# A change to a kernel

A Trainium2 kernel in Tile. Each change is traced through the code before it is run; then its result is given, and at the end why.

## The inputs

From the reference program:

~~~python
D_MODEL = 1024
BATCH = 1
SEQ = 256
DEPTH = 1
DEC_BATCH = 1
DEC_SEQ = 2048
PAST_LEN = 128
GRID_W = 64
WIN_ROWS = 8
WIN_COLS = 16
NA_HEADS = 8
NA_HEAD_DIM = D_MODEL // 16
NA_WIDTH = NA_HEADS * NA_HEAD_DIM
F_GROUPS = 8
F_GROUP_DIM = D_MODEL // 16
F_WIDTH = F_GROUPS * F_GROUP_DIM
MIX_WIDTH = NA_WIDTH + F_WIDTH
IN_WIDTH = 4 * NA_WIDTH + 2 * F_WIDTH
Q_BLOCK_COLS = 16
N_COL_BLOCKS = GRID_W // Q_BLOCK_COLS
K_SLAB_COLS = 2 * Q_BLOCK_COLS
RMS_EPS = 1e-6
NEG_INF = -1e30
kernel_name = 'hybrid_na_fourier_encoder'
_drawn_inputs = setup_inputs
def setup_inputs(seed: int = 0) -> dict:
    key = jax.random.key(seed)
    ks = jax.random.split(key, 12)
    f32 = jnp.float32
    nrm = lambda k, shp: jax.random.normal(k, shp, f32)
    return {
        'x_prompt': nrm(ks[0], (BATCH, SEQ, D_MODEL)),
        'x_sample': nrm(ks[1], (DEC_BATCH, DEC_SEQ, D_MODEL)),
        'w_in': nrm(ks[2], (DEPTH, D_MODEL, IN_WIDTH)) * D_MODEL ** -0.5,
        'rpb': nrm(ks[3], (DEPTH, NA_HEADS, 2 * WIN_ROWS - 1, 2 * WIN_COLS - 1)) * 0.5,
        'w_fourier': nrm(ks[4], (DEPTH, F_WIDTH, F_WIDTH)) * F_WIDTH ** -0.5,
        'b_fourier': nrm(ks[5], (DEPTH, F_WIDTH)) * 0.01,
        'g_pre': 1.0 + 0.1 * nrm(ks[6], (DEPTH, D_MODEL)),
        'g_na': 1.0 + 0.1 * nrm(ks[7], (DEPTH, NA_WIDTH)),
        'g_f': 1.0 + 0.1 * nrm(ks[8], (DEPTH, F_WIDTH)),
        'w_out': nrm(ks[9], (DEPTH, MIX_WIDTH, D_MODEL)) * MIX_WIDTH ** -0.5,
        'g_post': 1.0 + 0.1 * nrm(ks[10], (DEPTH, D_MODEL)),
    }
def setup_inputs(seed=0):
    import zlib
    import numpy as np
    out = dict(_drawn_inputs(seed))
    spreads = {}
    factors = {'b_fourier': 7.811}
    for name, (base, spread) in spreads.items():
        noise = np.random.default_rng([zlib.crc32(name.encode()), seed]).standard_normal(out[name].shape)
        drawn = base * np.exp(spread * noise) if base else spread * noise
        out[name] = __import__('jax').numpy.asarray(drawn.astype(out[name].dtype))
    for name, factor in factors.items():
        out[name] = (out[name] * factor).astype(out[name].dtype)
    return out
~~~

## The kernel

This version passes the check below. Parts that the changes do not touch are left out, as marked.

~~~python
from collections import deque
from contextlib import ExitStack
import numpy as np
import concourse.bacc as bacc
import concourse.bass as bass
import concourse.tile as tile
from concourse import mybir
from concourse.bass_utils import run_bass_kernel_spmd
F32 = mybir.dt.float32
F32R = mybir.dt.float32r
AF = mybir.ActivationFunctionType
ALU = mybir.AluOpType
PSUM = bass.MemoryType.PSUM
DRAM = bass.MemoryType.DRAM
TP, TS = 256, 2048
T = TP + TS
D = 1024
KC = 8
NA = 512
EPS = 1e-6
BIG = 1e30
NCOL = 1168
NG = 13
NK = 16
BP = (3, 5)
WP = (7, 9, 11)
HALF = ((0, 28), (4, 8), (12, 16), (20, 24))
KW = (24, 32, 32, 24)
KC0 = (0, 8, 24, 40)
KP0 = (0, 8, 24, 32)
ORD = ((0, 1, 2, 3, 4, 5, 6, 7, 8, 9, 10), (7, 8, 9, 10, 0, 1, 2, 3, 4, 5, 6))
YB = 2
NS = 2
PB = 2
WB = 2
SQ = 288
VB = 3
MAN = {mybir.EngineType.Activation, mybir.EngineType.DVE, mybir.EngineType.Pool, mybir.EngineType.SP}
# ... lines 39 to 156 left out
def pbc(ap, n=128):
    return bass.AP(tensor=ap.tensor, offset=ap.offset, ap=[[0, n]] + [list(d) for d in ap.ap[1:]])
def mm3(nc, out, lh, ll, rh, rl, first, last):
    nc.tensor.matmul(out, lh, rh, start=first, stop=False)
    nc.tensor.matmul(out, lh, rl, start=False, stop=False)
    nc.tensor.matmul(out, ll, rh, start=False, stop=last)
def build(tc, A, O):
# ... lines 164 to 166 left out
    cst = es.enter_context(tc.tile_pool(name="cst", bufs=1))
    dr = es.enter_context(tc.tile_pool(name="dr", bufs=1, space=DRAM))
    qD = dr.tile([4, 128, T], F32, name="qD")
    kD = dr.tile([4, 128, T], F32, name="kD")
    vD = [dr.tile([32, w, 512], F32, name="vD%d" % i) for i, w in enumerate(KW)]
    vP = dr.tile([4, 4, 32, 512], F32, name="vP")
    zD = dr.tile([2, 512, T], F32, name="zD")
    ZD = dr.tile([128, 16, 512], F32, name="ZD")
    uD = dr.tile([TP, 512], F32, name="uD")
    vN, uN = [dr.tile([2, 32, 32, 512], F32, name=n) for n in ("vN", "uN")]
    sD = dr.tile([5, 128, 4, 512], F32, name="sD")
    xD = dr.tile([7, 128, 4, 512], F32, name="xD")
    oD = dr.tile([T, D], F32, name="oD")
    yD = dr.tile([2, 4, 128, T], F32, name="yD")
    woD = dr.tile([2, 2, 4, 128, D], F32, name="woD")
    tD = dr.tile([4, 128, 2, 1520], F32, name="tD")
    ident = cst.tile([128, 128], F32, name="ident")
    ones = cst.tile([128, 1], F32, name="ones")
    nc.vector.memset(ones, 1.0)
    epst = cst.tile([128, 1], F32, name="epst")
    nc.vector.memset(epst, EPS)
    gpre = cst.tile([128, KC], F32, name="gpre")
    gmix = cst.tile([128, KC], F32, name="gmix")
    bfs = cst.tile([128, 4], F32, name="bfs")
    invt = cst.tile([128, 18], F32, name="invt")
    invf = cst.tile([128, 18], F32, name="invf")
    inva = cst.tile([128, 18], F32, name="inva")
    dnyq = cst.tile([128, 2], F32, name="dnyq")
    cm = cst.tile([128, 80], F32, name="cm")[:, :64].rearrange("p (b x) -> p b x", b=2)
    pf = ExitStack()
    gp = es.enter_context(tc.tile_pool(name="gp", bufs=NG))
    ph = ExitStack()
    hp = ph.enter_context(tc.tile_pool(name="hp", bufs=1))
    st = ph.enter_context(tc.tile_pool(name="st", bufs=2))
    ps = es.enter_context(tc.tile_pool(name="ps", bufs=3, space=PSUM))
    mmc = [0]
    def mmt(n):
        x = mmc[0] % 5 > 2
        mmc[0] += 1
        return ps.tile([128, n], F32, tag="t" if x else "a", name="mm", bufs=2 if x else 3)
    onesq = hp.tile([128, 128], F32, name="onesq")
    csm = hp.tile([128, 80], F32, name="csm")
    rmask = hp.tile([128, 16], F32, name="rmask")
    ssq = hp.tile([128, 32], F32, name="ssq")
    nc.gpsimd.memset(onesq, 1.0)
    def gt(shape, dtype, name):
        return gp.tile(shape, dtype, tag="g", name=name)
    def load(shape, src, name):
        t = gt(shape, F32, name)
        nc.sync.dma_start(t, src)
        return t
    US = [128, 2, 512]
    BS = [128, KC, 128]
    W = {"v": [], "u": []}
    wt = []
    wn = [0]
    def k8(dtype, name, shape=(128, 4, 512)):
        return hp.tile(list(shape), dtype, tag="k8", name=name, bufs=NK)
    def chunk():
        if wn[0] % 4 == 0:
            wt.append(k8(F32R, "wc"))
        wn[0] += 1
        return wt[-1][:, (wn[0] - 1) % 4]
    def split_w(m, src, ks=range(2)):
        for k in ks:
            h, l = chunk(), chunk()
            g = gpre[:, len(W[m]):len(W[m]) + 1]
            nc.scalar.activation(h, src[:, k], AF.Copy, scale=g)
            nc.vector.scalar_tensor_tensor(out=l, in0=src[:, k], scalar=g, in1=h.bitcast(F32),
                                           op0=ALU.mult, op1=ALU.subtract)
            W[m].append((h, l))
    def fold_u(raw, t):
        gj = raw.rearrange("p k (g j) -> p k g j", j=64)
        hgs = t.rearrange("p k (h g s) -> p k h g s", h=2, s=32)
        for k in range(2):
            nc.scalar.copy(hgs[:, k, :, :, 0], gj[:, k, :, ::32].rearrange("p g h -> p h g"))
        for h, op in ((0, ALU.add), (1, ALU.subtract)):
            nc.gpsimd.tensor_tensor(out=hgs[:, :, h, :, 1:], in0=gj[:, :, :, 1:32], in1=gj[:, :, :, 63:32:-1], op=op)
    PL = [(None, b) for b in range(2)] + [(s, b) for s in range(NS) for b in range(2)]
    def xsrc(c):
        return A["xt"][c] if c < 2 else A["xs"][c - 2]
    def row_tile(c):
        s, b = PL[c]
        return c if s is None else 2 + 4 * b + s
    def xload(c):
        xs[c] = load(BS, xsrc(c), "xr")
    def x_split(c, ks=slice(0, 8), cast=nc.scalar.copy):
        if c not in xh:
            xh[c] = gt(BS, F32R, "xh"), gt(BS, F32R, "xl")
        h, l = xh[c][0][:, ks], xh[c][1][:, ks]
        if cast:
            cast(h, xs[c][:, ks])
        if cast == nc.vector.tensor_copy:
            return
        nc.vector.tensor_tensor(out=l, in0=xs[c][:, ks], in1=h.bitcast(F32), op=ALU.subtract)
    def rows_load(i):
        xm[i] = k8(F32, "xm", (128, 2, D))
        nc.sync.dma_start(xm[i], A["xm"][2 * i:2 * i + 2].rearrange("t p d -> p t d"))
    def rows_square(i):
        t = xm.pop(i)
        for x in range(2):
            nc.scalar.activation(t[:, x], t[:, x], AF.Square, accum_out=ssq[:, 2 * i + x:2 * i + x + 1])
    def row_scales(c0, n):
        t, y, s = [st.tile([128, 8], F32, tag="r" + x, name="r" + x, bufs=1)[:, :n] for x in "tys"]
        p = ssq[:, c0:c0 + n]
        nc.scalar.activation(t, p, AF.Ln, scale=1.0 / D, bias=epst)
        nc.scalar.activation(y, t, AF.Exp, scale=-0.5)
        nc.vector.tensor_scalar(s, p, -0.5 / D, -0.5 * EPS, ALU.mult, ALU.add)
        nc.vector.tensor_tensor(out=t, in0=y, in1=y, op=ALU.mult)
        nc.vector.tensor_tensor(out=t, in0=t, in1=s, op=ALU.mult)
        nc.vector.scalar_tensor_tensor(out=invt[:, c0:c0 + n], in0=t, scalar=1.5, in1=y, op0=ALU.add, op1=ALU.mult)
    def spread(p, c0, n):
        for x in range(n):
            nc.tensor.matmul(p[:, 128 * x:128 * x + 128], onesq, dg[c0][:, 128 * x:128 * x + 128], start=True, stop=True)
        dg.pop(c0)
    def diag(c0, n):
        dg[c0] = et("dg")
        for x in range(n):
            nc.scalar.activation(dg[c0][:, 128 * x:128 * x + 128], ident, AF.Copy, scale=invt[:, c0 + x:c0 + x + 1])
    ivp, dg = {}, {}
    def diag_group(sg):
        for b in range(2):
            diag(2 + 8 * sg + 4 * b, 4)
    def spread_group(sg):
        ivp[sg] = [ps.tile([128, 512], F32, tag="b", name="iv", bufs=2) for b in range(2)]
        for b in range(2):
            spread(ivp[sg][b], 2 + 8 * sg + 4 * b, 4)
    def p_mm(m, c, kps):
        if (m, c) not in acc:
            acc[m, c] = ps.tile([128, 512], F32, tag="b", name="mm", bufs=2) if (m, c) == ("u", 2) else mmt(512)
        xh_, xl_ = xh[c]
        for kk in range(2 * kps[0], 2 * kps[-1] + 2):
            mm3(nc, acc[m, c], xh_[:, kk], xl_[:, kk], W[m][kk][0], W[m][kk][1], kk == 0, kk == KC - 1)
    def vu_out(m, c):
        s, b = PL[c]
        o = st.tile([128, 512], F32, tag="f", name=m + "o", bufs=3)
# ... lines 303 to 314 left out
    def put_rows(m, sg, b, s, o):
        r = 16 * sg + 4 * s
        nc.sync.dma_start((vN if m == "v" else uN)[b, r:r + 4].rearrange("r c e -> (r c) e"), o)
    VC = ((0, 0, 0, 24, 0), (1, 0, 8, 24, 0), (1, 1, 0, 8, 24), (2, 0, 24, 8, 0), (2, 1, 0, 24, 8), (3, 1, 8, 24, 0))
    def v_copy(i):
        x, b, c0, n, d0 = VC[i]
        nc.sync.dma_start(vD[x][:, d0:d0 + n], vN[b][:, c0:c0 + n])
    uu_ = {}
    def u_load(n2):
        t = uu_[n2] = hp.tile([128, 2, 512], F32R, tag="vw", name="ut", bufs=3)
        for a in range(4):
            nc.sync.dma_start(t[32 * a:32 * a + 32, 1].bitcast(F32), uN[a // 2][:, 16 * (a % 2) + n2])
    def u_split(n2):
        t = uu_[n2]
        nc.scalar.copy(t[:, 0], t[:, 1].bitcast(F32))
        nc.vector.tensor_tensor(out=t[:, 1], in0=t[:, 1].bitcast(F32), in1=t[:, 0].bitcast(F32), op=ALU.subtract)
    def u_stage1(n2):
        t = uu_.pop(n2)
        pz = ps.tile([128, 512], F32, tag="b", name="pz", bufs=2)
        mm3(nc, pz, f1h, f1l, t[:, 0], t[:, 1], True, True)
        z = st.tile([128, 512], F32, tag="f", name="z", bufs=3)
        nc.scalar.copy(z, pz)
        nc.sync.dma_start(ZD[:, n2, :], z)
    nq = {}
    bnew = {}
    f_ = lambda t: t.bitcast(F32)
    def n_load(x):
        if type(x) is tuple:
            nq[x] = k8(F32, "nx")
            nc.sync.dma_start(nq[x], A["xq"][0, x[0], x[1]])
            return
        nx = [k8(F32, "nx") for kh in range(2)]
        for kh in range(2):
            for b in range(2):
                nq[x, kh, b] = nx[kh][:, 2 * b:2 * b + 2]
                nc.sync.dma_start(nq[x, kh, b], A["xq"][1, kh, b][:, 2 * x:2 * x + 2])
    def n_scale(x, kh, b, ks=range(4)):
        v_ = nq[kh, b] if x is None else nq[x, kh, b]
        for k in ks if x is None else range(2):
            kk = 4 * kh + 2 * (x or 0) + k
            nc.vector.scalar_tensor_tensor(out=v_[:, k], in0=v_[:, k], scalar=gpre[:, kk:kk + 1],
                                           in1=ivp[int(x is not None)][b], op0=ALU.mult, op1=ALU.mult)
    def n_put(x, j, kh, b):
        nc.sync.dma_start(xD[j, :, 2 * x:2 * x + 2], nq[x, kh, b])
    def n_diff(x, q):
        n = lambda kh, b: nq[x, kh, b]
        T2 = lambda o, i, j, op: nc.gpsimd.tensor_tensor(out=o, in0=i, in1=j, op=op)
        if q == 0:
            for j, kh, b in ((6, 1, 1), (0, 0, 0), (1, 1, 0)):
                n_put(x, j, kh, b)
            return
        j, o, i0, i1, op = ((4, (1, 1), (1, 1), (0, 1), ALU.subtract), (3, (0, 1), (0, 1), (0, 0), ALU.subtract),
                            (2, (0, 0), (1, 1), (0, 0), ALU.add), (5, (1, 0), (0, 0), (1, 0), ALU.subtract))[q - 1]
        T2(n(*o), n(*i0), n(*i1), op)
        n_put(x, j, *o)
    def n_sum(x):
        if x == 0:
            nq["t3"] = k8(F32, "nt")
        o, i0, i1, op = (("t3", (1, 1), (0, 1), ALU.subtract), ((0, 1), (0, 1), (0, 0), ALU.subtract),
                         ((0, 0), "t3", (0, 0), ALU.add), ((1, 0), (0, 0), (1, 0), ALU.subtract))[x]
        nc.vector.tensor_tensor(out=nq[o], in0=nq[i0], in1=nq[i1], op=op)
    def n_first(j):
        src = nq[((0, 0), (1, 0), (0, 0), (0, 1), "t3", (1, 0), (1, 1))[j]]
        h, l = bnew[0, j] = [k8(F32R, "x" + x) for x in "hl"]
        nc.scalar.copy(h, src)
        nc.vector.tensor_tensor(out=l, in0=src, in1=f_(h), op=ALU.subtract)
    def b_get(j):
        h, l = [k8(F32R, "x" + x) for x in "hl"]
        nc.sync.dma_start(l.bitcast(F32), xD[j])
        bnew[1, j] = h, l
    def b_split(j):
        h, l = bnew[1, j]
        nc.scalar.copy(h, l.bitcast(F32))
        (nc.gpsimd if j in BP else nc.vector).tensor_tensor(out=l, in0=l.bitcast(F32), in1=h.bitcast(F32),
                                                            op=ALU.subtract)
    RV, RU = [], []
    def r_sum(q):
        x, y = divmod(q, 2)
        o, i0, i1, op = ((RV[0], RV[0], RU[0], ALU.subtract), (RU[0], RU[0], RU[1], ALU.add),
                         (RU[1], RU[1], RV[0], ALU.subtract), (RV[1], RV[1], RU[1], ALU.subtract))[x]
        ks = slice(2 * y, 2 * y + 2)
        nc.vector.tensor_tensor(out=o[:, ks], in0=i0[:, ks], in1=i1[:, ks], op=op)
    def r_put(x):
        nc.sync.dma_start(sD[x], (RU[1], RV[0], RU[0], RU[1], RV[1])[x])
    op_ = {}
    def op_load(j):
        if j < 2:
            l = [load(US, A["wv"][j][:, 2 * x:2 * x + 2], "vr") for x in range(2)]
        else:
            l = [gt(US, F32R, "vl") for x in range(2)]
            for x in range(2):
                nc.sync.dma_start(f_(l[x]), sD[(3, 2, 1, 0, 4)[j - 2]][:, 2 * x:2 * x + 2])
        op_[j] = [None, l]
    def op_split(j):
        r = op_[j][1]
        h = op_[j][0] = [gt(US, F32R, "vh"), hp.tile([128, 2, 512], F32R, tag="vw", name="vh", bufs=3)]
        l = op_[j][1] = [gt(US, F32R, "vl") for x in range(2)] if j < 2 else r
        for x in range(2):
# ... lines 413 to 417 left out
            else:
                nc.scalar.copy(h[x], src)
                nc.vector.tensor_tensor(out=l[x], in0=src, in1=f_(h[x]), op=ALU.subtract)
    def et(name):
        return st.tile([128, 512], F32, tag="e", name=name, bufs=6)
    def vu(sg, S, hooks):
        seq = [(j, s) for j in range(3) for s in S]
        for x in range(0, len(S), 2):
            seq += [(j, s) for j in (3, 4, 5) for s in S[x:x + 2]]
        seq += [(6, s) for s in S]
        loads, splits = {2: ({0: (2, 3), 3: (4,), 4: (5,), 6: (6,)}, {2: 2, 4: 3, 6: 4, 8: 5, 10: 6}),
                         4: ({0: (2,), 2: (3,), 6: (4,), 9: (5,), 14: (6,)}, {4: 2, 8: 3, 12: 4, 14: 5, 20: 6})}[len(S)]
        uc, u4 = {}, {}
        for i, (j, s) in enumerate(seq):
# ... lines 432 to 444 left out
            if j == 0:
                uc[s] = et("uc")
                nc.scalar.copy(uc[s], p)
            elif j == 2:
                T2(uc[s], uc[s])
# ... lines 450 to 452 left out
            else:
                o = st.tile([128, 512], F32, tag="f", name="vuo", bufs=3)
# ... lines 455 to 459 left out
    def pair(i):
        return i if i < 8 else 15 - i
    ASRC = ((0, 0), (0, 1), 1, 0, (1, 0), (1, 1), (0, 1))
    def w_load(i):
        wr[i] = [load(BS, A["wz"][2 * pair(i) + x], "wr") for x in range(2)]
    def w_sums(i, last=False):
        h = lambda f, k: wr[i][f][:, 4 * k:4 * k + 4]
        T2 = lambda o, i, j, op: nc.gpsimd.tensor_tensor(out=o, in0=i, in1=j, op=op)
        if last:
            T2(h(0, 1), h(0, 1), wo[i][:, 1], ALU.subtract)
            return
        wo[i] = gt([128, 2, 4, 128], F32, "ws")
        T2(wo[i][:, 0], h(1, 0), h(1, 1), ALU.add)
        T2(wo[i][:, 1], wo[i][:, 0], h(0, 0), ALU.subtract)
        T2(h(1, 0), h(0, 0), h(1, 0), ALU.subtract)
    def a_split(i, j):
# ... lines 476 to 478 left out
        if pair(i) < 6:
            nc.scalar.copy(o[:, 0], src)
            nc.vector.tensor_tensor(out=o[:, 1], in0=src, in1=o[:, 0].bitcast(F32), op=ALU.subtract)
        else:
# ... lines 483 to 489 left out
    def b_raw(b):
        wh, wl = [gt(BS, F32R, "w" + x) for x in "hl"]
        src = wp_[b]
        if b < 12:
            nc.scalar.copy(wh, src)
            (nc.gpsimd if b in WP else nc.vector).tensor_tensor(out=wl, in0=src, in1=wh.bitcast(F32), op=ALU.subtract)
        else:
            nc.scalar.activation(wh, src, AF.Copy, scale=-0.125)
            nc.vector.scalar_tensor_tensor(out=wl, in0=src, scalar=-0.125, in1=wh.bitcast(F32), op0=ALU.mult,
                                           op1=ALU.subtract)
        wb[b] = wh, wl
    mt = []
    def t_load(x):
        mt.append(k8(F32, "mt", (128, 2048)))
        nc.sync.dma_start(mt[0][:, :1520], A["tr"][x])
    def t_mask(x, q):
        t = mt[0][:, :1520].rearrange("p (i x) -> p i x", x=80)
        if q == 0:
            nc.vector.tensor_tensor(out=t, in0=csm.unsqueeze(1).to_broadcast([128, 19, 80]), in1=t, op=ALU.subtract)
        else:
            nc.gpsimd.tensor_tensor(out=t[:, 8:], in0=t[:, 8:],
                                    in1=rmask[:, :11].unsqueeze(2).to_broadcast([128, 11, 80]), op=ALU.add)
    def t_store(x):
        pr, h = divmod(x, 2)
        nc.sync.dma_start(tD[pr][:, h], mt.pop()[:, :1520])
    man = ExitStack()
    man.enter_context(tc.manual_schedule(engines=MAN))
    hot = ps.tile([128, 128], F32, tag="c", name="hot", bufs=1)
    for i in range(9):
        nc.tensor.matmul(hot, onesq, onesq, start=True, stop=True)
    warm = cst.tile([128, 1], F32, name="warm")
    f1 = st.tile([128, 128], F32, name="f1", bufs=1)
    f1h = st.tile([128, 128], F32R, name="f1h", bufs=1)
    f1l = st.tile([128, 128], F32R, name="f1l", bufs=1)
    acc, xs, xh, xm = {}, {}, {}, {}
    raw = {}
    RV.extend(k8(F32, "rv") for x in range(2))
    RU.extend(k8(F32, "ru") for x in range(2))
    part = lambda a, kp: a[:, kp % 2 * 2:kp % 2 * 2 + 2]
    def x_part(c, kp, q=nc.sync):
        if kp == 0:
            xs[c] = gt(BS, F32, "xr")
        ks = slice(2 * kp, 2 * kp + 2)
        q.dma_start(xs[c][:, ks], xsrc(c)[:, ks])
    nc.sync.dma_start(RV[0][:, 0], A["wv"][0][:, 0])
    nc.scalar.dma_start(gpre, A["gpre"])
    x_part(0, 0, nc.scalar)
    nc.scalar.preload_act_table_set("natural_log_exp_and_others")
    nc.scalar.copy(warm, ones)
    nc.sync.dma_start(RV[0][:, 1], A["wv"][0][:, 1])
    x_part(1, 0)
    x_part(2, 0)
    for kp in range(4):
        ks = slice(2 * kp, 2 * kp + 2)
        v = part(RV[kp // 2], kp)
        if kp:
            nc.sync.dma_start(v, part(A["wv"][kp // 2], kp))
            for c in range(3):
                x_part(c, kp)
        if kp == 0:
            x_split(0, ks, nc.vector.tensor_copy)
        split_w("v", v[:, 0:1], (0,))
        x_split(0, ks, None if kp == 0 else nc.scalar.copy)
        split_w("v", v[:, 1:2], (0,))
        x_split(1, ks)
        x_split(2, ks)
    for x in range(4):
        raw[x] = load(US, A["wu"][x], "wr")
    def u_prep(x):
        u = part(RU[x // 2], x)
        fold_u(raw[x], u)
        split_w("u", u)
    nc.sync.dma_start(ident, A["ident"])
    rows_load(0)
    rows_load(1)
# ... lines 565 to 567 left out
    rows_load(3)
    for kp in range(4):
        for c in range(3):
            p_mm("v", c, (kp,))
    u_prep(1)
    xload(4)
# ... lines 574 to 583 left out
    for c in range(3):
        vu_out("v", c)
    nc.scalar.copy(f1h, f1)
    nc.vector.tensor_tensor(out=f1l, in0=f1, in1=f1h.bitcast(F32), op=ALU.subtract)
    for kp in range(4):
        for c in range(3):
            p_mm("u", c, (kp,))
    for i in (3, 2, 4):
        rows_square(i)
    row_scales(4, 6)
    wp_ = []
    def wz_load(n):
        for x in range(n):
            wp_.append(load(BS, A["wz"][len(wp_)], "wr"))
    for c in range(3):
        vu_out("u", c)
    def wo_load(x):
        wor[x] = load((128, D), A["wo"][x // 4, x % 4], "wr")
    def wo_split(x):
        w = wor.pop(x)
        g = gmix[:, x:x + 1]
        o = k8(F32R, "wo", (128, 2, D))
        nc.scalar.activation(o[:, 0], w, AF.Copy, scale=g)
        nc.vector.scalar_tensor_tensor(out=o[:, 1], in0=w, scalar=g, in1=f_(o[:, 0]), op0=ALU.mult, op1=ALU.subtract)
        for y in range(2):
            nc.sync.dma_start(woD[x // 4, y, x % 4], f_(o[:, y]))
    wor = {}
    for c in range(3, 6):
# ... lines 612 to 619 left out
        if c == 4:
# ... lines 621 to 625 left out
            for k in range(KC):
                for t in range(2):
                    ts = slice(128 * t, 128 * t + 128)
                    nc.vector.scalar_tensor_tensor(out=xp[:, k, ts], in0=xs[t][:, k], scalar=gpre[:, k:k + 1],
                                                   in1=ivt[:, ts], op0=ALU.mult, op1=ALU.mult)
            nc.scalar.copy(hp_, xp)
            nc.vector.tensor_tensor(out=lp_, in0=xp, in1=f_(hp_), op=ALU.subtract)
        if c == 5:
# ... lines 634 to 639 left out
        if c == 3:
            ivt = ps.tile([128, 256], F32, tag="c", name="ivt", bufs=1)
# ... lines 642 to 644 left out
    for b in range(16):
# ... lines 646 to 669 left out
        o = st.tile([128, 256], F32, tag="f", name="f", bufs=3)
# ... lines 671 to 683 left out
    def call(f, *a):
        return lambda: f(*a)
    def t_step(x, j):
        if j == 0:
            t_load(x)
        if j in (3, 4):
            t_mask(x, j - 3)
        if j == 5:
            t_store(x)
    hooks = {}
    def at(i, f, *a):
        hooks.setdefault(i, []).append(call(f, *a))
# ... lines 696 to 705 left out
    def load_z(gq):
        r = []
        for j in range(2):
            z = gt([128, 2, 512], F32, "zg")
            for i in range(2):
                g8 = (gq * 4 + 2 * j + i) * 8
                nc.sync.dma_start(z[:, i, :], ZD[g8:g8 + 8].rearrange("o n c -> (o n) c"))
            r += [z[:, 0, :], z[:, 1, :]]
        return r
    def load_d(j):
        return load([128, 8, 128], A["d2"][:, 8 * j:8 * j + 8, :], "d2")
    zgs = []
    for i in range(16):
# ... lines 719 to 733 left out
        o = [st.tile([128, 1024], F32, tag="f", name="f", bufs=3) for x in range(2)]
        uu = {}
        def e_(name):
            uu[name] = st.tile([128, 512], F32, tag="e", name=name, bufs=6)
            return uu[name]
        def dst(f, b):
            if kind % 2 == 0:
                return o[f].rearrange("p (x b c) -> p b x c", b=2, c=32)[:, b]
            if kind == 1:
                return o[f][:, 512 * b:512 * b + 512]
            return o[f].rearrange("p (y b x c) -> p y x b c", y=2, b=2, c=16)[:, b]
        def src(a):
            if kind % 2 == 0:
                return a.rearrange("p (x c) -> p x c", c=32)
            if kind == 1:
                return a
            return a.rearrange("p (x b c) -> p x b c", b=2, c=16)
        def comb(f, b, u, p, op=ALU.add):
            nc.vector.tensor_tensor(out=dst(f, b), in0=src(uu[u]), in1=src(p), op=op)
        def store(f):
            ts = slice(TP + 1024 * sg, TP + 1024 * sg + 1024)
            if kind < 2:
                silu_[0] = nc.scalar.activation(o[f], o[f], AF.Silu)
                nc.sync.dma_start(zD[kind, (blk + f) * 128:(blk + f) * 128 + 128, ts], o[f])
            else:
                nc.sync.dma_start((kD if kind == 2 else qD)[blk + f, :, ts], o[f])
        silu_ = [None]
        for j in range(7):
# ... lines 762 to 827 left out
            if j == 0:
                nc.scalar.copy(e_("u0"), p)
            elif j == 1:
                comb(0, 0, "u0", p)
# ... lines 832 to 850 left out
    kp = es.enter_context(tc.tile_pool(name="kp", bufs=2, side="right"))
    tp = es.enter_context(tc.tile_pool(name="tp", bufs=1, side="right"))
    tp.tile([128, 72], F32, name="pad")
    jl = es.enter_context(tc.tile_pool(name="jl", bufs=3, side="right"))
    pq_ = ExitStack()
    sqp = pq_.enter_context(tc.tile_pool(name="sqp", bufs=1, side="right"))
    sqs = sqp.tile([128, T], F32, name="sqs")
    ab = pf.enter_context(tc.tile_pool(name="ab", bufs=1))
    ptb = [ps.tile([128, 512], F32, tag="t", name="ptb", bufs=2) for i in range(2)]
    for x in ptb:
        nc.vector.memset(x, 0.0)
    pg = ExitStack()
    sm = pg.enter_context(tc.tile_pool(name="smF", bufs=1))
    f256 = sm.tile([128, 2, 258], F32, name="f256")
    nc.sync.dma_start(f256, A["f256"])
    up = sm.tile([128, 2, 512], F32, name="up")
    nc.sync.dma_start(up, uD.rearrange("(t p) c -> p t c", p=128))
    zgs.append(load_z(3))
    cs2 = sm.tile([128, 2, 64], F32, name="cs2")
    nc.sync.dma_start(cs2, A["cs"])
    c32 = sm.tile([128, 4, 96], F32, name="c32")
    nc.sync.dma_start(c32, A["c32"])
    wf = sm.tile([128, 4, 512], F32, name="wf")
    nc.sync.dma_start(wf, A["wf"])
    AB = []
    for m in range(2):
        AB.append([ab.tile([128, 2, 1280], F32R, name=f"ab{x}{m}") for x in "hl"])
    a32 = ab.tile([96, NCOL], F32R, name="a32")
    AC = [[x[:, c % 2] for x in AB[c // 2]] for c in range(4)]
    def split_ps(dh, dl, src, vec=False):
        nc.vector.tensor_copy(dh, src) if vec else nc.scalar.copy(dh, src)
        nc.vector.tensor_tensor(out=dl, in0=src, in1=dh.bitcast(F32), op=ALU.subtract)
    def dft(p, c, pairs):
        sts = [(p[32 * r:32 * r + 32], slice(256, 512, 8)) for r in range(3)] if c == 4 else \
            [(p, slice(c * 128, c * 128 + 128))]
        for out, cols in sts:
            for x, (z, d) in enumerate(pairs):
                nc.tensor.matmul(out, z[:, cols], d, start=x == 0, stop=x == len(pairs) - 1)
    def split_ab(gq, c, view, p):
        if c < 4:
            split_ps(view(AC[c][0]), view(AC[c][1]), p, gq == 0 and c < 3)
        else:
            nc.scalar.copy(view(a32), p)
            lo = view(a32[64:96])
            nc.vector.tensor_tensor(out=lo, in0=p[64:96], in1=lo.bitcast(F32), op=ALU.subtract)
    def stage2(gq, zg, c):
# ... lines 897 to 899 left out
        p = ps.tile([np_, 4, 64], F32, tag="c" if x else "b", name="pab", bufs=1 if x else 2)
# ... lines 901 to 904 left out
        if gq == 0:
            p = ps.tile([np_, 1], F32, tag="a", name="pny")
            dft(p, c, [(zg[0], dnyq[:, m:m + 1])])
            split_ab(gq, c, lambda a: a[:, 1024:1025], p)
        if gq == 2:
            p = ps.tile([np_, 129], F32, tag="a", name="pup")
            dft(p, c, [(up[:, t], f256[:, t, 129 * m:129 * m + 129]) for t in range(2)])
            split_ab(gq, c, lambda a: a[:, 1025:1154], p)
    PQ = []
    w32 = ab.tile([96, 512], F32R, name="w32")
    def pq(m, c):
        if c == 0:
            PQ.append([gt([128, 2, 512], F32R, "pq" + x) for x in "hl"])
        p = ps.tile([128, 512], F32, tag="a", name="ppq")
        for x in range(2):
            nc.tensor.matmul(p[64 * x:64 * x + 64], cs2[:, m, :], wf[:, 2 * c + x, :], start=True, stop=True)
        split_ps(PQ[m][0][:, c], PQ[m][1][:, c], p)
    def pq32():
        p = ps.tile([96, 512], F32, tag="a", name="ppq")
        for c in range(4):
            nc.tensor.matmul(p, c32[:, c], wf[:, c], start=c == 0, stop=c == 3)
        nc.scalar.copy(w32, p)
        nc.vector.tensor_tensor(out=w32[32:64], in0=p[32:64], in1=w32[32:64].bitcast(F32), op=ALU.subtract)
# ... lines 928 to 934 left out
    def load_k(pr):
        k = KK[pr] = kp.tile([128, T], F32, tag="kh", name="kk")
        for x in range(2):
            ts = slice(x * (T // 2), (x + 1) * (T // 2))
            nc.sync.dma_start(k[:, ts], kD[pr, :, ts])
    KK = {}
    TB = {}
    def load_t(pr, kind):
        t = TB[pr, kind] = tp.tile([128, 2400], F32, tag="tb", name="tb", bufs=2)
        if kind == 0:
            nc.sync.dma_start(t[:, :512], A["tp"][pr])
            nc.sync.dma_start(t[:, 512:1792].rearrange("p (h x) -> p h x", h=2), tD[pr][:, :, :640])
        else:
            nc.sync.dma_start(t[:, :1760].rearrange("p (h x) -> p h x", h=2), tD[pr][:, :, 640:])
    def mask_p(pr):
        v = TB[pr, 0][:, :512].rearrange("p (b x c) -> p b x c", b=2, c=32)
        nc.gpsimd.tensor_tensor(out=v, in0=cm.unsqueeze(2).to_broadcast([128, 2, 8, 32]), in1=v, op=ALU.subtract)
    def group(pr, i):
        if i == 0:
            return dict(pr=pr, R=None, ts=slice(0, TP), nr=4, kw=(32, 32))
        R, hc = divmod(i - 1, 2)
        return dict(pr=pr, R=R, hc=hc, ts=slice(TP + 512 * R, TP + 512 * R + 512), nr=11 if R else 8,
                    kw=KW[2 * hc:2 * hc + 2])
    def halves(g):
        a, b = HALF[g["R"]]
        return [(0, 256, a)] if b == a + 4 and b % 16 else [(0, 128, a), (128, 128, b)]
    def prep(g):
        pr = g["pr"]
        ql = g["q"] = jl.tile([128, 256], F32, tag="q", name="q", bufs=4)
        if g["R"] is None:
            nc.sync.dma_start(ql, qD[pr, :, :TP])
            return
        for x, n, r in halves(g):
            t0 = TP + 1024 * (r // 16) + 512 * g["hc"]
            q = qD[pr, :, t0:t0 + 512].rearrange("p (b x) -> p b x", b=2)[:, :, 16 * (r % 16):16 * (r % 16) + n // 2]
            nc.sync.dma_start(ql.rearrange("p (b x) -> p b x", b=2)[:, :, x // 2:x // 2 + n // 2], q)
    def prep_v(g):
        cs = slice(g["pr"] * 128, g["pr"] * 128 + 128)
        v = g["v"] = jl.tile([128, 8, 128], F32, tag="v", name="v", bufs=VB)
        g["za"] = jl.tile([128, 256], F32, tag="za", name="za", bufs=VB)
        g["ch"], g["pp"] = [], []
        if g["R"] is None:
            nc.sync.dma_start(v[:, :4], vP.rearrange("k r c e -> (r c) k e")[:, :, cs])
            nc.sync.dma_start(g["za"], zD[1, cs, :TP])
            for b in range(2):
                g["ch"].append([(0, 128)])
                g["pp"].append([(0, x, 128, 2 * b + x, True, True) for x in range(2)])
            return
        r0, r1 = HALF[g["R"]]
        for b, w in enumerate(g["kw"]):
# ... lines 985 to 991 left out
            if g["R"]:
                g["ch"].append([(0, n), (n, n), (2 * n, 3 * w)])
                g["pp"].append([(1, None, n, 4 * b + 1, True, False), (2, None, 3 * w, 4 * b + 2, False, False),
                                (0, 0, n, 4 * b, False, False), (0, 1, n, 4 * b + 3, False, True)])
            else:
                g["ch"].append([(0, n), (n, n)])
                g["pp"].append([(j, x, n, 4 * b + 2 * x + j, j == 0, j == 1) for x in range(2) for j in range(2)])
        for x, n, r in halves(g):
            t0 = TP + 1024 * (r // 16) + 512 * g["hc"] + 32 * (r % 16)
            nc.sync.dma_start(g["za"][:, x:x + n], zD[1, cs, t0:t0 + n])
    def scores(g):
        nr = g["nr"]
        kk = KK[g["pr"]].rearrange("p (r c) -> p r c", c=64)
        if "w" in g:
            sp = [ps.tile([128, 352], F32, tag="c", name="s", bufs=1), *ptb,
                  ps.tile([128, 352], F32, tag="a", name="s", bufs=3)]
        else:
            sp = [ps.tile([128, 352], F32, tag="b" if x == 3 else "a", name="s", bufs=2 if x == 3 else 3)
                  for x in range(4)]
        R = g["R"]
        for b, w in enumerate(g["kw"]):
            if R is None:
                seq = [(y, 0, 4, 0, KP0[2 * b + y]) for y in range(2)]
            else:
                c0, r = KC0[2 * g["hc"] + b], 4 + HALF[R][0] - 4 * (R > 0)
                seq = [(0, r, 11, 0, c0), (1, r + 11, 4, 0, c0), (1, r + 4, 7, 4, c0)] if R else \
                    [(y, r + 24 * y, 8, 0, c0) for y in range(2)]
            for y, k, n, j, c0 in seq:
                for h in range(2):
                    hs = slice(64 * h, 64 * h + 64)
                    nc.tensor.matmul(sp[2 * b + h][64 * y:64 * y + 64, j * w:(j + n) * w],
                                     g["q"][hs, 128 * b + 64 * y:128 * b + 64 * y + 64],
                                     kk[hs, k:k + n, c0:c0 + w], start=True, stop=True)
        g["s"] = sp
        if "w" in g:
            return
        wide = [w == 32 and (g["R"] is not None or b) for b, w in enumerate(g["kw"])]
        g["w"] = [jp.tile([128, 2, 352 if x else 264], F32, tag="ww" if x else "wn", name="w", bufs=WB) for x in wide]
        g["m"] = [jp.tile([128, 8], F32, tag="m", name="m", bufs=4) for b in range(2)]
    def rows(a, w):
        return a.rearrange("p (i x) -> p i x", x=w)
    def bias_max(g, b, h):
        nr, w = g["nr"], g["kw"][b]
        n = nr * w
        if g["R"] is None:
            tv = rows(TB[g["pr"], 0][:, (2 * b + h) * n:(2 * b + h) * n + n], w)
        else:
            x0 = (g["R"] == 0) * 512 + h * nr * 80
            c0 = (0, 24, 24, 56)[2 * g["hc"] + b]
            tv = rows(TB[g["pr"], int(g["R"] > 0)][:, x0:x0 + nr * 80], 80)[:, :, c0:c0 + w]
        nc.vector.tensor_tensor_reduce(out=rows(g["w"][b][:, h, :n], w), in0=rows(g["s"][2 * b + h][:, :n], w), in1=tv,
                               scale=1.0, scalar=3.0e38, op0=ALU.add, op1=ALU.min, accum_out=g["m"][b][:, h:h + 1])
    def exps(g, b, h):
        w, m = g["w"][b][:, h, :g["nr"] * g["kw"][b]], g["m"][b]
        nc.scalar.activation(w, w, AF.Exp, bias=m[:, h:h + 1], scale=-1.0, accum_out=m[:, 2 + h:3 + h])
    def soft(g, b):
        m = g["m"][b]
        nc.vector.reciprocal(m[:, 4:6], m[:, 2:4])
        for h in range(2):
            w = g["w"][b][:, h, :g["nr"] * g["kw"][b]]
            nc.gpsimd.tensor_scalar(w, w, m[:, 4 + h:5 + h], 1.0, ALU.mult, ALU.mult)
    G = [group(pr, i) for pr in range(4) for i in range(9)]
    sc = kp.tile([128, T], F32, tag="kl", name="sc", bufs=1)
# ... lines 1055 to 1069 left out
    sm = pg.enter_context(tc.tile_pool(name="smY", bufs=2))
    sqy = pq_.enter_context(tc.tile_pool(name="sqy", bufs=1, side="right"))
    y0 = sqy.tile([128, 2, 4, 128], F32, name="y0")
    for t, (g, x) in enumerate(zip(G, (0, 512))):
# ... lines 1074 to 1078 left out
        g["m"] = [sqy.tile([128, 8], F32, name="m%d%d" % (t, b)) for b in range(2)]
    def y_mm(e, ti):
        n = 386 if ti == 2 else 384
        cs = slice(384 * ti, 384 * ti + n)
        p1 = ps.tile([128, 512], F32, tag="a", name="py1")
        p2 = ps.tile([128, 512], F32, tag="b", name="py2", bufs=2)
        es_ = slice(e * 128, e * 128 + 128)
        for m, p in ((0, p1), (1, p2)):
# ... lines 1087 to 1089 left out
            if m == (e == 0 and ti == 2):
                nc.tensor.matmul(p1[:, :n], w32[:, es_], a32[:, cs], start=False, stop=True)
        return p1, p2, n
    def y_out(e, ti, p1, p2, n, f=None):
        t1 = sm.tile([128, 386], F32, tag="t1", name="t1", bufs=3)
# ... lines 1095 to 1097 left out
        def comb(out, sl, op, view=None):
            a, b = t1[:, sl], p2[:, sl]
            if view is not None:
                a, b = view(a), view(b)
            nc.vector.tensor_tensor(out=out, in0=a, in1=b, op=op)
        nk = 4 if ti == 2 else 6
        k20 = 6 * ti
        v3 = lambda a: a.rearrange("p (k l) -> p k l", l=64)
        l0 = 1 if ti else 0
        Y3 = Y[:, TP:].rearrange("p (k l) -> p k l", l=128)
        comb(Y3[:, k20:k20 + nk, l0:64], slice(0, nk * 64), ALU.subtract, lambda a: v3(a)[:, :, l0:64])
        kend = 15 - k20 - nk
        comb(Y3[:, 15 - k20:kend if kend >= 0 else None:-1, 127:64:-1], slice(0, nk * 64), ALU.add,
             lambda a: v3(a)[:, :, 1:64])
        Yt = Y[:, TP:].rearrange("p (k l) -> p k l", l=64)
# ... lines 1113 to 1127 left out
    def first_soft(g, f=None):
        if f:
            for y in range(4):
                bias_max(g, *divmod(y, 2))
            f()
        for y in range(4):
            if f is None:
                bias_max(g, *divmod(y, 2))
            exps(g, *divmod(y, 2))
    order = ExitStack()
    for e in range(4):
        Y = sqy.tile([128, T], F32, tag="Y", name="Y", bufs=2)
        if e < 3:
# ... lines 1141 to 1150 left out
            for i in range(T // SQ if e < 2 else 1):
# ... lines 1152 to 1154 left out
                elif e == 2:
                    sq = sm.tile([128, SQ], F32, tag="sqf", name="sqf", bufs=2)
                    nc.scalar.activation(sq[:, :TP], Y[:, :TP], AF.Square)
                    nc.gpsimd.tensor_tensor(out=sqs[:, :TP], in0=sqs[:, :TP], in1=sq[:, :TP], op=ALU.add)
                else:
                    sq = sm.tile([128, SQ], F32, tag="sqf", name="sqf", bufs=2)
# ... lines 1161 to 1164 left out
        py = y_mm(e, 2)
        scores(G[0])
        first_soft(G[0], lambda: y_out(e, 2, *py))
        py = y_mm(e, 0)
# ... lines 1169 to 1171 left out
        sq = sm.tile([128, SQ], F32, tag="sqf", name="sqf", bufs=2)
        y_out(e, 0, *py, lambda: (nc.scalar.copy(y0h[0], y0[:, 0]),
                                  nc.scalar.activation(sq[:, :TP], Y[:, :TP], AF.Square)))
        nc.vector.tensor_tensor(out=y0h[1], in0=y0[:, 0], in1=y0h[0].bitcast(F32), op=ALU.subtract)
# ... lines 1176 to 1180 left out
        py = y_mm(e, 1)
# ... lines 1182 to 1188 left out
    jp = pt.enter_context(tc.tile_pool(name="jp", bufs=2))
    sm = pt.enter_context(tc.tile_pool(name="smA", bufs=2))
    ysq = sm.tile([128, T + 64], F32, name="ysq", bufs=1)
    gpb = sm.tile([128, D], F32, name="gpb", bufs=1)
    V = nc.vector
    def rsq_ops(dst, ssum, n, scale):
        l, y, s, t = [sm.tile([128, n], F32, tag="d%s%d" % (x, n), name="d" + x, bufs=1) for x in "lyst"]
        nc.scalar.activation(l, ssum, AF.Ln, scale=scale, bias=epst)
        nc.scalar.activation(y, l, AF.Exp, scale=-0.5)
        V.tensor_scalar(s, ssum, -0.5 * scale, -0.5 * EPS, ALU.mult, ALU.add)
        def second():
            V.tensor_tensor(out=t, in0=y, in1=y, op=ALU.mult)
            V.tensor_tensor(out=t, in0=t, in1=s, op=ALU.mult)
            V.scalar_tensor_tensor(out=dst, in0=t, scalar=1.5, in1=y, op0=ALU.add, op1=ALU.mult)
        later.append(second)
    later = []
    def run_later():
        while later:
            later.pop(0)()
    ftiles = [{"t": t, "half": 1} for t in range(18)]
    atiles = [{"t": t, "half": 0, "i": i} for i, t in enumerate((0, 1, 2, 3, 16, 17, *range(4, 16)))]
    def ys_load(d):
        t, half = d["t"], d["half"]
        ts = slice(t * 128, t * 128 + 128)
        d["raw"] = sm.tile([128, 4, 128], F32, tag="yr", name="yr", bufs=3)
        nc.sync.dma_start(d["raw"], yD[half, :, :, ts].rearrange("c p t -> p c t"))
        if half:
            d["z"] = sm.tile([128, 4, 128], F32, tag="yz", name="yz", bufs=1)
            nc.sync.dma_start(d["z"], zD[0, :, ts].rearrange("(c p) t -> p c t", p=128))
    def ys_mul(d):
        if d["half"]:
            nc.gpsimd.tensor_tensor(out=d["raw"], in0=d["raw"], in1=d["z"], op=ALU.mult)
    def y_parts(d):
        d["h"] = sm.tile([128, 4, 128], F32R, tag="yh", name="yh", bufs=3)
        d["l"] = sm.tile([128, 4, 128], F32R, tag="yl", name="yl")
    def y_hi(d):
        if "h" not in d:
            d["h"] = sm.tile([128, 4, 128], F32R, tag="yh", name="yh", bufs=3)
        nc.scalar.copy(d["h"], d["raw"])
    def y_lo(d):
        if "l" not in d:
            d["l"] = sm.tile([128, 4, 128], F32R, tag="yl", name="yl")
        V.tensor_tensor(out=d["l"], in0=d["raw"], in1=d["h"].bitcast(F32), op=ALU.subtract)
    def ys_split(d):
        y_hi(d)
        y_lo(d)
    def out_mm(d, n, js, p, w):
        for j in js:
            c, x = divmod(j, 3)
            nc.tensor.matmul(p, (d["l"] if x == 2 else d["h"])[:, c], w(n, int(x == 1), c), start=j == 0, stop=j == 11)
    def of_load(d):
        d["of"] = gt([128, D], F32, "of")
        nc.sync.dma_start(d["of"], oD[d["t"] * 128:d["t"] * 128 + 128, :])
    def xt_load(d):
        d["xt"] = gt([128, D], F32, "xt")
        nc.sync.dma_start(d["xt"], A["xn"][d["t"] * 128:d["t"] * 128 + 128, :])
    def f_mm(k, js=range(12)):
        d, n = ftiles[k // 2], k % 2
        if js[0] == 0:
            d["p"] = ps.tile([128, 512], F32, tag="b", name="po", bufs=2)
        out_mm(d, n, js, d["p"], lambda n, x, c: wo1[n][c][:, x])
    def a_mm(d, n, js=range(12)):
        if js[0] == 0:
            d["p"] = ps.tile([128, 512], F32, tag="a" if n else "b", name="po", bufs=3 if n else 2)
        out_mm(d, n, js, d["p"], lambda n, x, c: WO[x][:, c, n * 512:n * 512 + 512])
    def f_evac(k):
        d, n = ftiles[k // 2], k % 2
        t, p = d["t"], d.pop("p")
        if n == 0:
            d["o"] = gt([128, D], F32, "ofs")
        o = d["o"]
        ns = slice(n * 512, n * 512 + 512)
        if n:
            nc.scalar.activation(o[:, ns], p, AF.Copy, scale=invf[:, t:t + 1])
            nc.sync.dma_start(oD[t * 128:t * 128 + 128, :], o)
        else:
            V.tensor_scalar(o[:, ns], p, invf[:, t:t + 1], None, ALU.mult)
    def f_norm(ts):
        p = ps.tile([128, 18], F32, tag="c", name="pfn", bufs=1)
        for t in ts:
            nc.tensor.matmul(p[:, t:t + 1], sqs[:, t * 128:t * 128 + 128], ones, start=True, stop=True)
        ts = slice(ts[0], ts[-1] + 1)
        rsq_ops(invf[:, ts], p[:, ts], ts.stop - ts.start, 1.0 / 512)
    def a_norm(ds):
        p = ps.tile([128, 128], F32, tag="c", name="pna", bufs=1)
        for j, d in enumerate(ds):
            nc.tensor.matmul(p[:, j:j + 1], ysq[:, d["i"] * 128:d["i"] * 128 + 128], ones, start=True, stop=True)
        n = len(ds)
        rsq_ops(inva[:, ds[0]["i"]:ds[0]["i"] + n], p[:, :n], n, 1.0 / 512)
    def transp(g, b):
        ch = g["ch"][b]
        n, z = len(ch) * 128, ch[0][1]
        o = jp.tile([128, 2, 384], F32, tag="pt", name="pt", bufs=PB)
        for h in range(2):
            for j, (c0, nk) in enumerate(ch):
                nc.tensor.transpose(ptb[h][:nk, j * 128:j * 128 + 128], g["w"][b][:, h, c0:c0 + nk], ident)
            if h == 0:
                nc.scalar.copy(o[:z, h, :n], ptb[h][:z, :n])
            else:
                V.tensor_copy(o[:z, h, :n], ptb[h][:z, :n])
        g["pt"] = g.get("pt", []) + [o]
    yt = {}
    def pv(g):
        pr, R = g["pr"], g["R"]
        p = ps.tile([128, 2, 128], F32, tag="c", name="pv", bufs=1)
        for b, pp in enumerate(g["pp"]):
            for j, y, nk, v, first, last in pp:
                o = slice(0, 128) if y is None else slice(64 * y, 64 * y + 64)
                for h in range(2):
                    hs = slice(64 * h, 64 * h + 64)
                    nc.tensor.matmul(p[hs, b, o], g["v"][:nk, v, hs], g["pt"][b][:nk, h, j * 128 + o.start:j * 128 + o.stop],
                                     start=first, stop=last)
        ts = g["ts"]
        if R is None:
            hc = 0
            za = g["za"].rearrange("p (b r x c) -> p b x r c", b=2, x=2, c=16)
            view = lambda a: a.rearrange("p (r b x c) -> p b x r c", b=2, x=2, c=16)
            cut = lambda a: a.rearrange("p b (x r c) -> p b x r c", x=2, c=16)
            cuts = lambda a: [a[:, b] for b in range(2)]
        else:
            cuts = lambda a: [a]
            hc = g["hc"]
            za = g["za"].rearrange("p (r b c) -> p b r c", b=2, c=16)
            view = lambda a: a.rearrange("p (r x b c) -> p x b r c", x=2, b=2, c=16)[:, hc]
            cut = lambda a: a.rearrange("p b (r c) -> p b r c", c=16)
        p4 = cut(p)
        both = lambda f, *a: [f(*x) for x in zip(*(cuts(y) for y in a))]
        if hc == 0:
            yt[0] = jp.tile([128, 512], F32, tag="y", name="y", bufs=YB)
        y = yt[0][:, :ts.stop - ts.start]
        both(lambda o, i, z: V.tensor_tensor(out=o, in0=i, in1=z, op=ALU.mult), view(y), p4, za)
        if pr == 0:
            both(lambda o, i: nc.scalar.activation(o, i, AF.Square), view(ysq[:, ts]), p4)
        else:
            sq = jp.tile([128, 256], F32, tag="sqa", name="sqa", bufs=2)
            s4 = cut(sq.rearrange("p (b x) -> p b x", b=2))
            nc.scalar.activation(sq, p.rearrange("p b x -> p (b x)"), AF.Square)
            both(lambda o, i: nc.gpsimd.tensor_tensor(out=o, in0=o, in1=i, op=ALU.add), view(ysq[:, ts]), s4)
        if R is None or hc:
            if R == 0:
                for x, r in enumerate(HALF[0]):
                    nc.sync.dma_start(yD[0, pr, :, TP + 64 * r:TP + 64 * r + 256], y[:, 256 * x:256 * x + 256])
            else:
                t0 = 0 if R is None else TP + 64 * HALF[R][0]
                nc.sync.dma_start(yD[0, pr, :, t0:t0 + y.shape[1]], y)
    WO = []
    NT = {4: range(2, 4), 8: range(4, 8), 10: range(8, 13), 12: range(13, 18)}
    YSQ = {2: [(Y2, 256, 512), (Y2, 512, 1024)], 3: [(Y, 256, 512), (Y2, 1024, 1664)], 4: [(Y2, 1664, 2304)],
# ... lines 1337 to 1356 left out
    for k in range(2, len(G) + 1):
        pr, i = divmod(k, 9)
        g, f = G[k] if k < len(G) else None, G[k - 1] if k else None
        if pr < 3:
            if i == 3:
# ... lines 1362 to 1368 left out
        if k == 23:
            wp = pt.enter_context(tc.tile_pool(name="wp", bufs=1, side="right"))
            WO.extend(wp.tile([128, 4, D], F32R, name="w0%d" % x) for x in range(2))
# ... lines 1372 to 1426 left out
        if k == 12:
            pq_.close()
        if k + 1 < len(G):
            prep_v(G[k + 1])
        if k + 3 < len(G):
            prep(G[k + 3])
        if k == 28:
            xk = [kp.tile([128, T], F32, tag=x, name="xk", bufs=n) for x, n in (("kh", 2), ("kl", 1))]
# ... lines 1435 to 1445 left out
    def evac(d, p, ns, q):
        of, sa = d["of"], d["sa"]
        V.scalar_tensor_tensor(out=of[:, ns], in0=p, scalar=inva[:, d["i"]:d["i"] + 1], in1=of[:, ns],
                               op0=ALU.mult, op1=ALU.add)
        jk = sm.tile([128, 512], F32, tag="jk", name="jk", bufs=1)
        nc.scalar.activation(jk[:, :ns.stop - ns.start], of[:, ns], AF.Square, accum_out=sa[:, q:q + 1])
    def a_evac(d, n):
        if n == 0:
            d["sa"] = sm.tile([128, 6], F32, tag="sa", name="sa")
        evac(d, d.pop("p"), slice(n * 512, n * 512 + 512), n)
    def part_sum(sa):
        V.tensor_scalar(sa[:, 2:3], sa[:, 0:1], 1.0 / D, EPS, ALU.mult, ALU.add)
        V.tensor_scalar(sa[:, 4:5], sa[:, 2:3], -0.5, None, ALU.mult)
    def guess(d, q=1):
        sa = d["sa"]
        r = d["r"] = sm.tile([128, 4], F32, tag="sr", name="sr")
        nc.scalar.activation(r[:, 3:4], sa[:, q:q + 1], AF.Ln, scale=1.0 / D, bias=sa[:, 2:3])
        nc.scalar.activation(r[:, 1:2], r[:, 3:4], AF.Exp, scale=-0.5)
    def factor(d, q=1):
        sa, r = d["sa"], d["r"]
        s, y, x = r[:, 0:1], r[:, 1:2], r[:, 2:3]
        V.tensor_scalar(s, sa[:, q:q + 1], -0.5 / D, sa[:, 4:5], ALU.mult, ALU.add)
        V.tensor_scalar(x, y, s, y, ALU.mult, ALU.mult)
        V.tensor_scalar(s, x, 1.5, y, ALU.add, ALU.mult)
    def residual(d, n):
        of, xt, s = d["of"], d["xt"], d["r"][:, 0:1]
        ns = slice(n * 512, n * 512 + 512)
        if "og" in d:
            V.scalar_tensor_tensor(out=xt[:, ns], in0=d["og"][:, ns], scalar=s, in1=xt[:, ns], op0=ALU.mult,
                                   op1=ALU.add)
        else:
            V.scalar_tensor_tensor(out=of[:, ns], in0=ptb[n], scalar=s, in1=of[:, ns], op0=ALU.mult, op1=ALU.mult)
            nc.gpsimd.tensor_tensor(out=xt[:, ns], in0=of[:, ns], in1=xt[:, ns], op=ALU.add)
        nc.sync.dma_start(O["yo"][d["t"] * 128:d["t"] * 128 + 128, ns], xt[:, ns])
    def last_tile(d, b):
        og = d["og"] = gt([128, D], F32, "og")
        nc.gpsimd.tensor_tensor(out=og[:, :512], in0=d["of"][:, :512], in1=gpb[:, :512], op=ALU.mult)
        for q, ns in enumerate((slice(512, 896), slice(896, 1024))):
            p = ps.tile([128, 384], F32, tag="a", name="pl", bufs=3)[:, :ns.stop - ns.start]
            for j in range(12):
                c, x = divmod(j, 3)
                nc.tensor.matmul(p, (d["l"] if x == 2 else d["h"])[:, c], WO[x == 1][:, c, ns], start=j == 0,
                                 stop=j == 11)
            if q == 0:
# ... lines 1490 to 1496 left out
        guess(d, 3)
        V.tensor_tensor(out=og[:, 512:], in0=ptb[1], in1=d["of"][:, 512:], op=ALU.mult)
        factor(d, 3)
        for n in range(2):
            residual(d, n)
    for j, d in enumerate(atiles):
# ... lines 1503 to 1517 left out
        if j == 0:
            for n in range(2):
                nc.scalar.copy(ptb[n], gpb[:, n * 512:n * 512 + 512])
        if j == 17:
            last_tile(d, atiles[16])
# ... lines 1523 to 1536 left out
def kernel(**inputs):
    arrays = {**layout({k: np.asarray(v) for k, v in inputs.items()}), **constants()}
    nc = bacc.Bacc("TRN2", target_bir_lowering=False, num_devices=1, dynamic_dma_scratch_size=1024)
    A = {k: nc.dram_tensor(k, v.shape, mybir.dt.from_np(v.dtype), kind="ExternalInput").ap()
         for k, v in arrays.items()}
    O = {"yo": nc.dram_tensor("yo", (T, D), F32, kind="ExternalOutput").ap()}
    with tile.TileContext(nc) as tc:
        build(tc, A, O)
    r = run_bass_kernel_spmd(nc, [arrays], core_ids=[0])
    y = np.asarray(r.results[0]["yo"])
    return y[:TP].reshape(1, TP, D), y[TP:].reshape(1, TS, D)
~~~

## The check

Each version is built for the chip and then run in the instruction-level simulator with its race detector on. The run must end, and the outputs must be finite and agree with the reference within bounds. A version can fail by a data race, a semaphore race, a deadlock, NaN or inf, wrong values, a read of memory that it has not written, or a refusal by the build. The simulator fills memory that was never written with NaN and refuses most reads of bytes that still belong to an earlier tile. Tile gives a tile its slot at its first write; tiles of one tag take their slots in the order in which the code first writes them, while other ready work may be reordered; a deadlock over slots is found when the kernel is built. The race detector takes semaphore waits and drains, with what follows from them, as order. Queue order serves between TensorE's matmuls and transposes, except in the row-tile case below; on another engine it does not order a compute instruction's write after an earlier compute instruction's read, whatever the distance. It also counts as data races, when nothing orders them, two engines on one PSUM bank and 32-partition quadrant, reads included; two matmuls from different row tiles of one tiling mode into one bank and quadrant; and two Pool instructions in which different Q7 cores both read or both write the same 16 partitions, the cores being counted from each operand's start partition. A wait on an engine's compute instruction covers its earlier compute instructions. Most reads of SBUF or PSUM bytes last written under another tensor's name are refused, padding included.

## Change 1, to the kernel above

~~~diff
--- before.py
+++ after.py
@@ -526,14 +526,14 @@
     RV.extend(k8(F32, "rv") for x in range(2))
     RU.extend(k8(F32, "ru") for x in range(2))
     part = lambda a, kp: a[:, kp % 2 * 2:kp % 2 * 2 + 2]
-    def x_part(c, kp, q=nc.sync):
+    def x_part(c, kp):
         if kp == 0:
             xs[c] = gt(BS, F32, "xr")
         ks = slice(2 * kp, 2 * kp + 2)
-        q.dma_start(xs[c][:, ks], xsrc(c)[:, ks])
+        nc.sync.dma_start(xs[c][:, ks], xsrc(c)[:, ks])
     nc.sync.dma_start(RV[0][:, 0], A["wv"][0][:, 0])
     nc.scalar.dma_start(gpre, A["gpre"])
-    x_part(0, 0, nc.scalar)
+    x_part(0, 0)
     nc.scalar.preload_act_table_set("natural_log_exp_and_others")
     nc.scalar.copy(warm, ones)
     nc.sync.dma_start(RV[0][:, 1], A["wv"][0][:, 1])
@@ -1279,13 +1279,15 @@
         ch = g["ch"][b]
         n, z = len(ch) * 128, ch[0][1]
         o = jp.tile([128, 2, 384], F32, tag="pt", name="pt", bufs=PB)
+        m = len(ch)
         for h in range(2):
             for j, (c0, nk) in enumerate(ch):
-                nc.tensor.transpose(ptb[h][:nk, j * 128:j * 128 + 128], g["w"][b][:, h, c0:c0 + nk], ident)
-            if h == 0:
-                nc.scalar.copy(o[:z, h, :n], ptb[h][:z, :n])
-            else:
-                V.tensor_copy(o[:z, h, :n], ptb[h][:z, :n])
+                for y in range(2):
+                    ys, x = slice(64 * y, 64 * y + 64), 64 * (h * m + j)
+                    nc.tensor.transpose(ptb[y][:nk, x:x + 64], g["w"][b][ys, h, c0:c0 + nk], ident[ys, ys])
+        ov = o.rearrange("p h (j y x) -> p y h j x", y=2, x=64)
+        for y, copy in ((0, nc.scalar.copy), (1, V.tensor_copy)):
+            copy(ov[:z, y, :, :m], ptb[y][:z, :n].rearrange("p (h j x) -> p h j x", h=2, x=64))
         g["pt"] = g.get("pt", []) + [o]
     yt = {}
     def pv(g):
~~~

### Trace

1. The diff, hunk by hunk.
- Hunk 1: `x_part` loses its queue argument. The first load, `xs[0][:, 0:2]` (tag "g"), moves from the ScalarE queue to `nc.sync`. Shapes, tags and addresses stay.
- Hunk 2: `transp` replaces each 128-partition transpose by two 64-partition ones, with input `g["w"][b][ys, h, c0:c0 + nk]`, identity `ident[ys, ys]` and output `ptb[y][:nk, x:x + 64]`. The two PSUM tiles of tag "t" are now split by query half y instead of head h. The two copies into `o` (tag "pt") use new views and come after all transposes.

2. Hunk 1, dependencies. `xs[0][:, 0:2]` is read by `x_split(0, ks, nc.vector.tensor_copy)` and then by the subtract; Tile puts the wait on the DMA's completion whichever queue issued it. The SP queue now holds `RV[0][:, 0]`, `xs[0]`, `RV[0][:, 1]`, `xs[1]`, `xs[2]`. Can the new entry block SP? It is the first write of tag "g", with `NG = 13` slots free, so it waits for no release. The order of first writes in tag "g" is unchanged. The load is fp32 to fp32, a plain copy, legal from SP. No wait leaves with it: the ScalarE queue only loses an issue with no inputs on chip.

3. Column range in `ptb[y]`, `[128, 512]` fp32, one bank each. `x = 64 * (h * m + j)`.
- R is None: `ch = [(0, 128)]`, m = 1, x = 0, 64; columns 0..127; n = 128.
- R = 0: m = 2, x = 0, 64, 128, 192; columns 0..255; n = 256.
- R > 0: m = 3, x = 0, 64, 128 for h = 0 and 192, 256, 320 for h = 1; columns 0..383; n = 384.
The last column is 383 < 512. The copy reads `ptb[y][:z, :n]` with `n = len(ch) * 128 = 2 * m * 64`, exactly the columns written.

4. The name `n` in `prep_v` is set in left-out lines. From `(2 * n, 3 * w)` with `nr = 11`, and `(0, n), (n, n)` with `nr = 8`, 4w fits both: 2·4w + 3w = 11w and 2·4w = 8w. So nk is 128 or 96 for the first chunks and 96 or 72 for the third; all are at most 128 output partitions from partition 0.

5. Shapes of one transpose. Input `[64, nk]` on partitions 64y..64y+63, identity `ident[ys, ys]` `[64, 64]` on the same partitions, output `[nk, 64]`. The diagonal block of a 128×128 identity is itself an identity, so the output holds `w[64y + q, h, c0 + k]` at partition k, column x + q. Both operands start at the same partition, 0 or 64, and the Trainium skill's "TensorE: Matmul & The Clock Gate" allows tile positions 0/32/64/96 matched to the operands' start partitions. All operands are fp32 in SBUF, the output fp32 in PSUM. `scores` uses 64-row operands `hs` at 0 and 64 likewise.

6. Layout of `o`. `o` is `[128, 2, 384]`; `"p h (j y x) -> p y h j x"` with y = 2, x = 64 gives j = 3. `ov[:z, y, :, :m]` element (h, j, x) sits at `o[:, h, 128j + 64y + x]`. The source view `"p (h j x) -> p h j x"` with h = 2, x = 64 gives j = n/128 = m, and element (h, j, x) sits at column 64(hm + j) + x, matching step 3. The old code placed query 64y + x of chunk j at `o[:, h, 128j + 64y + x]`. The two agree, so `pv`, which reads `g["pt"][b][:nk, h, j * 128 + o.start:j * 128 + o.stop]`, gets the same values. Each view has three free dims, `[2, m, 64]` on both sides, with steps 384, 128, 1 in `o`; these lie within the row.

7. Row tiles and banks. The y = 0 transposes use array rows 0..63, the y = 1 transposes rows 64..127: different row tiles. Do two row tiles write one bank and quadrant? The Trainium skill's "PSUM — Partial Sum Buffer" states that this raises a collision. Within one call y = 0 always writes `ptb[0]` and y = 1 always `ptb[1]`, two live tiles in two banks. The next call (b = 1, or the next group) keeps the same pairing, and its write into `ptb[y]` waits on the earlier copy out of `ptb[y]`, which itself waited on the earlier transposes. Each bank sees a single row tile from `transp`.

8. Other TensorE writers of `ptb`. In `scores`, with `"w" in g`, `sp = [c, ptb[0], ptb[1], a]`, so `ptb[0]` takes h = 1 (rows 64..127) and `ptb[1]` takes h = 0 (rows 0..63), the opposite pairing. Can such a matmul race a transpose into the same bank? Those scores are read by `bias_max` on VectorE, and the first transpose overwriting that bank carries a write-after-read wait on those reads; the reads waited on the matmuls. That chain orders them. The branch is entered for the groups given "w" early, `zip(G, (0, 512))`, whose `scores` calls stand before the `transp` loop; `scores(G[0])` is printed there, and the rest is left out. `mmt` tiles of tag "t" were released before `ptb` took the slots. The later ScalarE copies of `gpb` into `ptb[n]` are ordered by Tile as writes after the last copies out.

9. Two readers in one bank? In `transp` ScalarE reads only `ptb[0]`, VectorE only `ptb[1]`. Both write `o`, in SBUF, at interleaved 64-column blocks that share no byte; at most Tile adds a wait, and neither copy depends on later work of the other engine.

10. Unwritten bytes. With m = 3 the third chunk writes partitions 0..3w−1, while the copy reads `:z`, z = 4w. Partitions 3w..4w−1 at columns 128..191 and 320..383 are read unwritten in that call. `nc.vector.memset(x, 0.0)` wrote all 128 × 512 of both tiles under the name `ptb`, so the read is of written, finite bytes. `pv` reads only `:nk` for that chunk, so they reach no output. In `o`, the two copies together cover `[:z, both h, :128m]`, the old region.

11. Written-bits. Each transpose writes its own columns once and is not an accumulation group; no partial sum lives in `ptb` during `transp`. Clearing bits over the bank leaves the data of earlier columns in place.

12. Order and deadlock. The ScalarE copy now follows all 4m transposes in program order, not just those of h = 0. The h = 1 transposes need `soft(g, b)` on Pool, after `exps` on ScalarE. The placement lines are left out, but program order must put `soft(g, b)` before `transp(g, b)` for the old code to have read scaled weights, so every dependency points backward. The first write of `o` is still the ScalarE copy, at nearly the same place; `PB = 2` and no space changes.

13. Weighing. No certain fault was found. The riskiest new access is the pair of row-tile transposes into PSUM, closed by `ptb[y][:nk, x:x + 64]`, which ties each row tile to its own bank. The remaining risks are a build refusal of the 64-row fp32 transpose and a row-tile conflict with writers in left-out lines. The forecast is a pass.

Verdict before the run: it passes the check (chance of passing: 82 in 100).

### Result

The version passed the check. It also gave the right result on a Trainium2 chip.

## Why change 1 passed

A near version failed with a data race:

~~~text
PsumBankConflict: PSUM bank conflict (core 0): PE WRITE(ptb_4839) and the earlier PE WRITE(ptb_4839) both use PSUM bank 4, partitions 0-31, and nothing orders them: the earlier instruction is PE instruction #2925 and engine PE is only synchronized with PE instructions through #2895. PSUM collision: two Tensor Engine matmuls from different row tiles (stationary operands at SBUF partitions 0 and 64, tiling mode 64x128) write the same PSUM bank quadrant (partitions 0-127 and 0-127) without ordering. The PE array runs different row tiles of one tiling mode concurrently; on trn2 this is NRT error 1004 (PSUM_COLLISION) at 4 or more fp32 columns per matmul and silently wrong sums at 1-2 columns.
[cut]
~~~

From that version to this one:

~~~diff
--- before.py
+++ after.py
@@ -1280,14 +1280,13 @@
         n, z = len(ch) * 128, ch[0][1]
         o = jp.tile([128, 2, 384], F32, tag="pt", name="pt", bufs=PB)
+        m = len(ch)
         for h in range(2):
             for j, (c0, nk) in enumerate(ch):
                 for y in range(2):
-                    ys = slice(64 * y, 64 * y + 64)
-                    nc.tensor.transpose(ptb[h][:nk, j * 128 + 64 * y:j * 128 + 64 * y + 64], g["w"][b][ys, h, c0:c0 + nk],
-                                        ident[ys, ys])
-            if h == 0:
-                nc.scalar.copy(o[:z, h, :n], ptb[h][:z, :n])
-            else:
-                V.tensor_copy(o[:z, h, :n], ptb[h][:z, :n])
+                    ys, x = slice(64 * y, 64 * y + 64), 64 * (h * m + j)
+                    nc.tensor.transpose(ptb[y][:nk, x:x + 64], g["w"][b][ys, h, c0:c0 + nk], ident[ys, ys])
+        ov = o.rearrange("p h (j y x) -> p y h j x", y=2, x=64)
+        for y, copy in ((0, nc.scalar.copy), (1, V.tensor_copy)):
+            copy(ov[:z, y, :, :m], ptb[y][:z, :n].rearrange("p (h j x) -> p h j x", h=2, x=64))
         g["pt"] = g.get("pt", []) + [o]
     yt = {}
~~~

The point of risk is the split of each transpose into two 64-partition ones. The y = 0 transpose takes `g["w"][b][ys, ...]` and `ident[ys, ys]` from partition 0, the y = 1 transpose from partition 64, so they are different row tiles of one tiling mode.

The deciding rule is that two row tiles must not write one PSUM bank and quadrant unordered, and TensorE queue order does not order them. The message states it, and the Trainium skill's "PSUM — Partial Sum Buffer" agrees: error 1004 at 4 or more fp32 columns.

The near version wrote `ptb[h][:nk, j * 128 + 64 * y:j * 128 + 64 * y + 64]`. For one h, y = 0 and y = 1 went back to back into the same tile, 64 columns each. Disjoint columns do not help. That fits the message: two PE writes to `ptb_4839`, bank 4, stationary operands at partitions 0 and 64.

The passing version writes `ptb[y][:nk, x:x + 64]`, so inside `transp` each bank takes one row tile. The head moves into the column, `x = 64 * (h * m + j)`, ending at column 383 of 512. The view `ov[:z, y, :, :m]` puts each block back at column 128j + 64y of `o[:, h]`, where `pv` reads it.

The trace in hindsight. Step 7 decided it: y = 0 always writes `ptb[0]` and y = 1 always `ptb[1]`, one row tile per bank.

Step 4 guessed n = 4w from the printed chunk lists, since n is set in left-out lines, and step 10 built its partition ranges on that guess. Step 8 rested on left-out lines for when `scores` writes `ptb` and what orders it against `transp`. Step 12 rested on left-out lines for the place of `soft` before `transp`.

The result settles both doubts of step 13: the build accepted the 64-row fp32 transpose, and the race detector found no row-tile conflict with other writers of `ptb`.

To carry over. When a matmul or transpose is split by the start partition of its SBUF operands (0 and 64), check which index picks the PSUM tile: two row tiles of one tiling mode need different banks or quadrants unless a wait or a drain orders their writes, since disjoint columns of one bank and TensorE queue order do not keep them apart.
